# A change to a kernel

A Trainium2 kernel in raw Bass. Each change is traced through the code before it is run; then its result is given, and at the end why.

## The inputs

From the reference program:

~~~python
D_MODEL = 1024
BATCH = 1
SEQ = 512
DEPTH = 2
MIX_WIDTH = D_MODEL
POOL_WIDTH = MIX_WIDTH // 4
POOL_WINDOWS = (2, 4, 8, 16)
POOL_GROUPS = len(POOL_WINDOWS)
POOL_GROUP_DIM = POOL_WIDTH // POOL_GROUPS
HEAD_DIM = 64
ATTN_WIDTH = MIX_WIDTH - POOL_WIDTH
N_HEADS = ATTN_WIDTH // HEAD_DIM
DILATED_PATTERNS = ((128, 1), (512, 4), (2048, 16))
ROPE_THETA = 500000.0
ROPE_DIM = HEAD_DIM // 4
D_FF = 2816
IN_PROJ_WIDTH = POOL_WIDTH + 3 * ATTN_WIDTH
NORM_EPS = 1e-6
MASK_VALUE = -1e30
DEPTH_2 = 1
D_MIX = D_MODEL
D_A = D_MIX // 2
D_B = D_MIX - D_A
H_A = D_A // HEAD_DIM
H_B = D_B // HEAD_DIM
N_KV = 2
GQA = H_B // N_KV
D_KV = N_KV * HEAD_DIM
CHUNK = 128
CMP_BLOCK = 32
CMP_STRIDE = 16
CMP_HIDDEN = 256
SEL_BLOCK = 64
N_SELECT = 16
WINDOW = 512
Q_BLOCK = 128
N_GATES = 3
D_IN = 2 * D_A + D_B + 6 * D_KV + N_GATES * H_B
D_FF_2 = int(math.ceil(8 * D_MODEL / 3 / 256)) * 256
EPS = 1e-6
NEG = -1e30
FORCE = 1e4
_first_inputs = second_inputs
def setup_inputs(seed=0):
    out = dict(first_inputs(seed))
    for name, value in second_inputs(seed + 1).items():
        if name != "x":
            out[name + "_2"] = value
    return out
def setup_inputs(seed=0):
    import zlib
    import numpy as np
    out = dict(_drawn_inputs(seed))
    spreads = {}
    factors = {}
    for name, (base, spread) in spreads.items():
        noise = np.random.default_rng([zlib.crc32(name.encode()), seed]).standard_normal(out[name].shape)
        drawn = base * np.exp(spread * noise) if base else spread * noise
        out[name] = __import__('jax').numpy.asarray(drawn.astype(out[name].dtype))
    for name, factor in factors.items():
        out[name] = (out[name] * factor).astype(out[name].dtype)
    return out
~~~

## The kernel

This version passes the check below. Parts that the changes do not touch are left out, as marked.

~~~python
from contextlib import ExitStack
import numpy as np
import concourse.bass as bass
from concourse import mybir
F32 = mybir.dt.float32
F32R = mybir.dt.float32r
I32 = mybir.dt.int32
ALU = mybir.AluOpType
ACT = mybir.ActivationFunctionType
P = 128
T = 512
D = 1024
KT = D // P
DEPTH = 2
DFF = 2816
FT = DFF // P
NQ = T // P
HD = 64
EPS = 1e-6
SCALE = HD ** -0.5
NEG = -1e30
POOL_W = 256
PAIRS = 6
# ... lines 24 to 26 left out
NKV = 2
NCMP = (T - 32) // 16 + 1
CH = 256
NGATE = 24
SLABS = 16
U_FFN = 3 * FT
U_PROJ = 2 + 3 * PAIRS
U_OUT = KT
U_LAYER = 2 * U_FFN + U_PROJ + U_OUT
U_PROJ2 = 18
U_BLOCK2 = DEPTH * U_LAYER
U_ALL = U_BLOCK2 + U_PROJ2 + U_OUT + U_FFN
ORDER2 = [12, 13, 4, 5, 6, 7, 0, 1, 2, 3, 14, 16, 15, 17, 8, 9, 10, 11]
# ... lines 40 to 45 stand in the diff
    c = np.arange(T + 384)[None, :]
    d = c - 384 - p
    count = (np.abs(d) <= 64) * 1 + ((d % 4 == 0) & (np.abs(d) <= 256)) + (d % 16 == 0)
    band = np.where(count > 0, np.log(np.maximum(count, 1)) / SCALE, NEG)
# ... lines 50 to 54 left out
    for g, w in enumerate(WINDOWS):
        lo = np.maximum(pos - w // 2, 0)
# ... lines 57 to 67 left out
def build(nc, d):
    ctx = ExitStack()
    with ctx:
        def sem(name):
            return ctx.enter_context(nc.semaphore(name))
        def sb(name, shape, dt=F32, at=ctx):
            return at.enter_context(nc.sbuf_tensor(name, shape, dt))
        parts = ExitStack()
        xh = sb("xh", [P, KT, T], F32R, at=parts)
# ... lines 77 to 86 left out
        sq = sb("sq", [P, 4, T])
        rstd = sb("rstd", [P, T])
        ident = sb("ident", [P, P])
# ... lines 90 to 96 stand in the diff
        band = sb("band", [P, T + 384], at=block1)
        invcount = sb("invcount", [P, 2, T], at=block1)
# ... lines 99 to 108 stand in the diff
        ml1 = sb("ml1", [P, KT, T], F32R, at=mix1)
        vraw = sb("vraw", [P, T], at=mix1)
        qk = sb("qk", [P, 2, T], at=mix1)
        qs = sb("qs", [P, 2, 2, T], F32R, at=mix1)
        ks = sb("ks", [P, 2, 2, T], F32R, at=mix1)
# ... lines 114 to 128 left out
        acth = sb("acth", [P, FT, T], F32R, at=ffn)
        actl = sb("actl", [P, FT, T], F32R, at=ffn)
# ... lines 131 to 156 left out
        rstd2 = sb("rstd2", [P, T], at=mix2)
# ... lines 158 to 188 left out
        cden = sb("cden", [P, NQ], at=attn2)
        attn2.close()
# ... lines 191 to 197 stand in the diff
        pos_in = sem("pos_in")
        w1k_in = sem("w1k_in")
        w1v_in = sem("w1v_in")
        out_done = [sem(f"out_done{part}") for part in range(4)]
        split_begun = sem("split_begun")
        hi_split = sem("hi_split")
        split_done = sem("split_done")
        unit_used = sem("unit_used")
        x_done = sem("x_done")
        sq_done = sem("sq_done")
        sq_used = sem("sq_used")
        ss_done = sem("ss_done")
# ... lines 210 to 218 stand in the diff
        act_done = sem("act_done")
        acc_done = sem("acc_done")
        trig = sem("trig")
        trig_act = sem("trig_act")
        tables_done = sem("tables_done")
# ... lines 224 to 247 left out
        mh_done = sem("mh_done")
# ... lines 249 to 305 left out
        pv2_done = sem("pv2_done")
        hi2_done = sem("hi2_done")
# ... lines 308 to 335 stand in the diff
                sp.dma_start(dst[tuple([slice(None)] * len(dst.shape))], d[name]).then_inc(const2_in, 16)
            for half in range(2):
                sp.dma_start(w2k[:, :, HD * half:HD * half + HD], d["w2k_2"]).then_inc(const2_in, 16)
                sp.dma_start(bsb[HD * half:HD * half + HD, :, :],
                             d["bs_2"][half:half + 1].to_broadcast([HD, 4, P])).then_inc(const2_in, 16)
            sp.dma_start(w1[:, :, :], d["w1k_2"]).then_inc(w1k_in, 16)
            for e in range(2):
                load_pair((U_BLOCK2 // 4 + 1) * 2 + e, e, False)
            sp.wait_ge(hid_mm, 1)
            sp.dma_start(w1[:, :, :], d["w1v_2"]).then_inc(w1v_in, 16)
# ... lines 346 to 355 left out
        def _(pool):
            with pool.Fori(0, U_ALL // 4) as i:
                for e in range(2):
                    for h in range(2):
# ... lines 360 to 364 left out
                        src = raw[:, e, h, :].rearrange("p (k n) -> p k n", k=8)
# ... lines 366 to 368 left out
                        nc.gpsimd.tensor_tensor(wl[:, h, :, :], src, wh[:, h, :, :].bitcast(F32),
                                                ALU.subtract).then_inc(split_done, 1)
        @block.tensor
        def _(pe):
            pe.nop().then_inc(unit_used, 2)
            pe.nop().then_inc(tr_done, 4)
            pe.nop().then_inc(pv_done, 2)
            pe.nop().then_inc(tr2_done, 4)
            pe.nop().then_inc(pv2_done, 2)
            pe.nop().then_inc(ctr_done, 1)
            def split_product(bank, slot, k, rh, rl, start, stop):
# ... lines 380 to 394 stand in the diff
                def low(e):
                    for k in range(KT):
                        pe.wait_ge(xl_done, ready * 8 + (k + 1))
                        mm = nc.tensor.matmul(banks[e][:, :], wh[:, e, k, :], xl[:, k, :], start=False,
                                              stop=(k == KT - 1))
                    mm.then_inc(unit_used, 1)
                pe.wait_ge(split_done, u + 1)
                for k in range(KT):
                    pe.wait_ge(xh_done, ready * 8 + (k + 1))
                    high(0, k)
                pe.wait_ge(split_done, u + 2)
                for k in range(4):
                    high(1, k)
                low(0)
                for k in range(4, KT):
                    high(1, k)
                low(1)
            def unit_blocks(u, slot, bank, ks, hi=xh, lo=xl):
                for k in ks:
                    if k == 0:
                        pe.wait_ge(split_done, u + 1)
                    mm = split_product(bank[:, :], slot, k, hi[:, k, :], lo[:, k, :], k == 0, k == KT - 1)
                if ks[-1] == KT - 1:
                    mm.then_inc(unit_used, 1)
            def feed_forward(n, prep, ready, u0):
                first_units(ready, u0, B[0:2])
                unit_blocks(u0 + 2, 0, B[2], range(4))
                sum_of_sums(prep, B[7])
                unit_blocks(u0 + 2, 0, B[2], range(4, KT))
                unit_blocks(u0 + 3, 1, B[3], range(KT))
                with pe.Fori(1, FT // 2) as i:
# ... lines 426 to 451 stand in the diff
                unit_blocks(u0 + 2, 0, B[6], range(4))
                sum_of_sums(l * 3 + 1, B[7])
                unit_blocks(u0 + 2, 0, B[6], range(4, KT))
                for n, bank in ((3, B[3]), (4, B[4])):
                    unit_blocks(u0 + n, n % 2, bank, range(KT))
# ... lines 457 to 462 left out
                def pair_steps(j, e, more):
# ... lines 464 to 490 left out
                    def values(s):
# ... lines 492 to 497 left out
                        for kt in range(NQ):
                            mm = nc.tensor.matmul(B[7][:, c:c + HD], pt[:, s % 2, kt * P:(kt + 1) * P],
# ... lines 500 to 502 left out
                    for s in range(8):
# ... lines 504 to 508 left out
                        if s == 1:
                            pe.wait_ge(v_evac, pair + 1)
                            pe.wait_ge(ml_done, l * 8 + j + 1)
                            for kt in range(NQ):
                                tr = nc.tensor.transpose(B[6][:, kt * P:(kt + 1) * P],
                                                         vraw[:, kt * P:(kt + 1) * P], ident[:, :])
                            tr.then_inc(vt_done, 1)
                        if s in (2, 4) and not more:
                            t = s // 2 - 1
                            pe.wait_ge(pool_step, (l + 1) * POOL_OPS)
# ... lines 519 to 525 stand in the diff
                            turn(s - 2)
# ... lines 527 to 551 left out
                out_blocks(0, [KT - 1])
# ... lines 553 to 565 stand in the diff
                for k in range(KT):
                    o = B[0][0:NGATE, :]
                    nc.tensor.matmul(o, wgh[:, k, :], xh[:, k, :], start=(k == 0), stop=False)
                    nc.tensor.matmul(o, wgh[:, k, :], xl[:, k, :], start=False, stop=False)
                    mm = nc.tensor.matmul(o, wgl[:, k, :], xh[:, k, :], start=False, stop=(k == KT - 1))
                mm.then_inc(gate_mm, 1)
# ... lines 572 to 578 left out
            def sum_squares2(n, src, bank):
                for t in range(4):
                    pe.wait_ge(sq2_done, 4 * n + t + 1)
                    mm = nc.tensor.matmul(bank[:, :], ones[:, :], src[:, t, :], start=(t == 0), stop=(t == 3))
# ... lines 583 to 652 left out
            for n in range(2, U_PROJ2):
                if n >= 4:
                    pe.wait_ge(evac2, n - 3)
# ... lines 656 to 661 stand in the diff
            def turn2_(g, s):
# ... lines 663 to 671 left out
            def compressed_scores(g, hh):
                pe.wait_ge(cpt_done, g * 4 + (hh + 1))
                for i in range(NQ):
                    o = B[5][:, (NCMP + 1) * i:(NCMP + 1) * (i + 1)]
                    nc.tensor.matmul(o, qs2[:, hh, i * P:(i + 1) * P], kch[:, :], start=True, stop=False)
                    mm = nc.tensor.matmul(o, qs2[:, hh, i * P:(i + 1) * P], kcl[:, :], start=False, stop=True)
# ... lines 678 to 730 left out
            for m in range(2):
                unit_blocks(u0 + (U_PROJ2 + m), m % 2, B[m], range(4), mh2, ml2)
            for k in range(4, KT):
                pe.wait_ge(ml2_done, k + 1)
                unit_blocks(u0 + U_PROJ2, 0, B[0], [k], mh2, ml2)
# ... lines 736 to 768 stand in the diff
                    for e in range(2):
                        act.wait_ge(gu_evac, i * 4 + (n * 2 * FT + (2 * e + 1)))
                        nc.scalar.activation(gn[:, e, :], gn[:, e, :], ACT.Silu).then_inc(silu_done, 1)
# ... lines 772 to 782 left out
            def mixer1(l):
                high_q(l * PAIRS, 0)
                high_k(l * PAIRS, 0)
                def pair_steps(j, e, more):
# ... lines 787 to 792 left out
                    for s in range(8):
# ... lines 794 to 797 left out
                        nc.scalar.activation(sc[:, s % 4, :], sc[:, s % 4, :], ACT.Exp, bias=sneg[:, s:s + 1],
                                             scale=SCALE, accum_out=sden[:, c:c + 1]).then_inc(exp_done, 1)
# ... lines 800 to 805 left out
                        if s in (3, 5) and not more:
# ... lines 807 to 813 stand in the diff
                    copy_turn(7)
                    act.wait_ge(ot_done, pair + 1)
                with act.Fori(0, 2) as it:
                    for e in range(2):
                        pair_steps(it * 2 + e, e, True)
                        act.nop().then_inc(out_turn, 1)
                        nc.scalar.activation(mh1[:, bass.ds(it * 2 + (2 + e), 1), :].rearrange("p a t -> p (a t)"),
                                             B[6][:, :], ACT.Copy).then_inc(mh_done, 1)
# ... lines 822 to 843 stand in the diff
            def root_of(n):
                act.wait_ge(mean2, n + 1)
                nc.scalar.activation(rstd2[:, :], rstd2[:, :], ACT.Sqrt).then_inc(root2, 1)
            def hidden(which, bank):
# ... lines 848 to 907 left out
            with act.Fori(0, NKV) as g:
# ... lines 909 to 923 left out
                for s in range(16):
# ... lines 925 to 928 left out
                    for c in range(2):
                        src = sc2[:, s % 4, c, 0:n]
# ... lines 931 to 943 left out
            normed(2, oall, gu, 4)
# ... lines 945 to 951 stand in the diff
            V = nc.vector
            dve.nop().then_inc(t_done, 2)
            dve.nop().then_inc(ml_done, 1)
            dve.nop().then_inc(otok_done, 1)
# ... lines 956 to 1026 stand in the diff
                        dve.wait_ge(act_done, f + (n * FT - 1))
                    for j, dst in ((0, gn), (1, un)):
                        dve.wait_ge(unit_used, f * 2 + (ffn_unit[0] + (j + 3)))
                        V.tensor_tensor(dst[:, e, :], B[2 * e + j][:, :], rstd[:, :], ALU.mult)\
                            .then_inc(gu_evac, 1)
                def finish(f, e, at):
                    h, lo = acth[:, at, :], actl[:, at, :]
                    if not isinstance(at, int):
                        h, lo = h.rearrange("p a t -> p (a t)"), lo.rearrange("p a t -> p (a t)")
                    dve.wait_ge(gu_evac, f * 2 + (n * 2 * FT + 2))
                    dve.wait_ge(silu_done, f + (n * FT + 1))
                    V.tensor_tensor(h, gn[:, e, :], un[:, e, :], ALU.mult).then_inc(act_part, 1)
                    V.tensor_tensor(un[:, e, :], gn[:, e, :], un[:, e, :], ALU.mult).then_inc(act_part, 1)
                    dve.wait_ge(act_part, f * 2 + (n * 2 * FT + 2))
                    V.tensor_tensor(lo, un[:, e, :], h.bitcast(F32), ALU.subtract).then_inc(act_done, 1)
                evacuate(0, 0)
                evacuate(1, 1)
                finish(0, 0, 0)
                with dve.Fori(1, FT // 2) as i:
                    evacuate(i * 2, 0)
                    finish(i * 2 - 1, 1, bass.ds(i * 2 - 1, 1))
                    evacuate(i * 2 + 1, 1)
                    finish(i * 2, 0, bass.ds(i * 2, 1))
# ... lines 1050 to 1056 stand in the diff
                V.tensor_tensor(cosr[:, :], cos[:, :], rstd[:, :], ALU.mult).then_inc(pool_step, 1)
                V.tensor_tensor(sinr[:, :], sin[:, :], rstd[:, :], ALU.mult).then_inc(pool_step, 1)
                ps = l * POOL_OPS
                dve.wait_ge(pool_step, ps + 4)
                def rope(pair, which, u, bank, part=None):
                    n = pair * 2 + which
                    if part != 1:
                        dve.wait_ge(unit_used, u + 3)
                        V.tensor_tensor(ropet[:, 1, :], bank[:, :], cosr[:, :], ALU.mult).then_inc(rope_a, 1)
# ... lines 1066 to 1126 left out
                def pair_steps(j, e, more, pooled=False):
# ... lines 1128 to 1131 left out
                    for s in range(8):
# ... lines 1133 to 1148 left out
                        for n in range(len(pool_ops) * s // 8, len(pool_ops) * (s + 1) // 8) if pooled else ():
                            after, o, in0, in1, op = pool_ops[n]
                            dve.wait_ge(pool_step, ps + after)
                            V.tensor_tensor(o, in0, in1, op).then_inc(pool_step, 1)
# ... lines 1153 to 1159 stand in the diff
                        rope(pair + 1, 1, u + 1, B[1 - slot], 1)
                        low_k(pair + 1, 1 - e)
                    dve.wait_ge(exp_done, step0 + 8)
                    dve.wait_ge(otok_done, pair + 1)
                    V.reciprocal(srec[:, :], sden[:, :]).then_inc(rec_done, 1)
# ... lines 1165 to 1171 left out
                def output(done, at):
                    h, lo = mh1[:, at, :], ml1[:, at, :]
                    if not isinstance(at, int):
                        h, lo = h.rearrange("p a t -> p (a t)"), lo.rearrange("p a t -> p (a t)")
                    dve.wait_ge(mh_done, done)
                    V.tensor_tensor(lo, B[6][:, :], h.bitcast(F32), ALU.subtract).then_inc(ml_done, 1)
                with dve.Fori(0, 2) as it:
                    for e in range(2):
                        pair_steps(it * 2 + e, e, True)
                        output(l * 8 + it * 2 + (e + 1), bass.ds(it * 2 + (2 + e), 1))
                pair_steps(4, 0, True, True)
# ... lines 1183 to 1221 stand in the diff
            dve.wait_ge(wg_part, 1)
            V.tensor_tensor(wgl[:, :, :], wg[:, :, :], wgh[:, :, :].bitcast(F32), ALU.subtract).then_inc(wg_done, 1)
            V.tensor_tensor(wst[:, :, :], wst[:, :, :],
                            causal[:, :].rearrange("p (a n) -> p a n", a=1).to_broadcast([P, 8, P]), ALU.mult)\
                .then_inc(ws_done, 1)
            def bank(n):
                dve.wait_ge(unit_used, u0 + n + 3)
                return B[4 + n % 4]
            def scaled(n, dst, last):
                V.tensor_tensor(dst, bank(n)[:, :], rstd[:, :], ALU.mult).then_inc(last, 1)
# ... lines 1232 to 1237 left out
            def normalised_v():
# ... lines 1239 to 1259 left out
            def gated(t):
# ... lines 1261 to 1264 left out
                V.tensor_tensor(svt(t), B[2 * (t % 2)][:, :].rearrange("p (c n) -> p c n", c=NQ),
                                bsb[:, t:t + 1, :].to_broadcast([P, NQ, P]), ALU.add).then_inc(sv_add, 1)
                dve.wait_ge(sv_add, t + 1)
                V.tensor_tensor(gu[:, t, :], gu[:, t, :], shifted[:, t % 2, :], ALU.mult).then_inc(a_done, 1)
            def normed(n, src, base):
                for t in range(4):
                    V.scalar_tensor_tensor(src[:, t, :], src[:, t, :], vec2[:, n, t:t + 1], rstd2[:, :],
                                           ALU.mult, ALU.mult).then_inc(norm_mul, 1)
                for t in range(4):
                    dve.wait_ge(norm_mul, 4 * (n - 1) + t + 1)
                    dve.wait_ge(mh2_done, 4 * (n - 1) + t + 1)
# ... lines 1276 to 1282 stand in the diff
            halves = [0]
            for n in range(U_PROJ2):
# ... lines 1285 to 1422 left out
                normalise2(15)
                output2(1, g * 16 + 18)
# ... lines 1425 to 1437 stand in the diff
def lay_out(inputs):
    a = {k: np.asarray(v) for k, v in inputs.items()}
    def cols(w, c):
        return w[:, c:c + P].reshape(8, P, P).transpose(1, 0, 2)
    units = []
    def ffn(g, u, dn):
# ... lines 1444 to 1451 stand in the diff
        w = a["w_in"][l]
        pooled = [cols(w, 0), cols(w, P)]
# ... lines 1454 to 1464 left out
    for u, unit in enumerate(units):
# ... lines 1466 to 1473 left out
        "gains": tiles(np.stack([a["ffn1_norm"], a["mix_norm"], a["ffn2_norm"]], 1)),
        "gains2": tiles(np.stack([a["final_norm"], a["norm_mix_w_2"][0], a["norm_ffn_w_2"][0], a["final_norm_w_2"]])),
        "poolw": a["pool_w"].reshape(DEPTH, 2, P, HD).transpose(2, 0, 1, 3),
        "poolscale": tiles(a["pool_scale"]),
# ... lines 1478 to 1502 left out
~~~

## The check

Each version is built for the chip and then run in the instruction-level simulator with its race detector on. The run must end, and the outputs must be finite and agree with the reference within bounds. A version can fail by a data race, a semaphore race, a deadlock, NaN or inf, wrong values, a read of memory that it has not written, or a refusal by the build. The simulator fills memory that was never written with NaN and refuses most reads of bytes that still belong to an earlier tile.

## Change 1, to the kernel above

~~~diff
--- before.py
+++ after.py
@@ -40,6 +40,8 @@
 HEAD_ORDER = np.r_[0:8, 16:40, 8:16, 40:64]
 ROPE_READS = 5
 LAG2 = 3
+def down_bank(m):
+    return 4 + m % 4
 TILES2 = (3, 0, 2, 1)
 def shape_constants():
     p = np.arange(P)[:, None]
@@ -90,7 +92,7 @@
         ones = sb("ones", [P, P])
         gains = sb("gains", [P, DEPTH, 3, KT])
         gains2 = sb("gains2", [P, 4, KT])
-        gain = sb("gain", [P, 3, KT])
+        gain12 = sb("gain12", [P, KT])
         block1 = ExitStack()
         cos = sb("cos", [P, T], at=block1)
         sin = sb("sin", [P, T], at=block1)
@@ -99,10 +101,7 @@
         ropecol = sb("ropecol", [P, 4], at=block1)
         poolw = sb("poolw", [P, DEPTH, 2, HD], at=block1)
         poolscale = sb("poolscale", [P, DEPTH, 2], at=block1)
-        poolw_now = sb("poolw_now", [P, 2, HD], at=block1)
-        poolscale_now = sb("poolscale_now", [P, 2], at=block1)
         mix1 = ExitStack()
-        posi = sb("posi", [P, T], I32, at=mix1)
         cosr = sb("cosr", [P, T], at=mix1)
         sinr = sb("sinr", [P, T], at=mix1)
         mh1 = sb("mh1", [P, KT, T], F32R, at=mix1)
@@ -191,7 +190,7 @@
         mix2.close()
         B = [ctx.enter_context(nc.psum_tensor(f"bank{i}", [P, T], F32)) for i in range(8)]
         raw_in = [sem("raw_in0"), sem("raw_in1")]
-        x_in = [sem("x_in0"), sem("x_in1")]
+        x_in = [sem(f"x_in{part}") for part in range(4)]
         gains_in = sem("gains_in")
         const_in = sem("const_in")
         const2_in = sem("const2_in")
@@ -210,9 +209,10 @@
         xh_done = sem("xh_done")
         xl_done = sem("xl_done")
         mean_done = sem("mean_done")
+        both_means = sem("both_means")
         root_done = sem("root_done")
         rstd_done = sem("rstd_done")
-        layer_set = sem("layer_set")
+        gain12_set = sem("gain12_set")
         gu_evac = sem("gu_evac")
         silu_done = sem("silu_done")
         act_part = sem("act_part")
@@ -308,28 +308,25 @@
         lo2_done = sem("lo2_done")
         o2_done = sem("o2_done")
         fin_done = sem("fin_done")
-        N_CONST = 5
+        N_CONST = 7
         N_CONST2 = 14
         STAGED = 4
         LOW_PARTS = 7
-        LAYER_COPIES = 3
         block = ctx.enter_context(nc.Block())
         @block.sync
         def _(sp):
-            sp.dma_start(posi[:, :], d["positions"].to_broadcast([P, T])).then_inc(pos_in, 16)
-            sp.dma_start(ropecol[:, :], d["c_rope"]).then_inc(pos_in, 16)
-            sp.dma_start(x[:, 0:4, :], d["x"][:, 0:4, :]).then_inc(x_in[0], 16)
             def load_pair(pair, e, first):
                 if not first:
                     sp.wait_ge(split_done, pair * 2 - 2)
                 sp.dma_start(raw[:, e, :, :], d["stream"][pair]).then_inc(raw_in[e], 16)
             load_pair(0, 0, True)
-            sp.dma_start(x[:, 4:8, :], d["x"][:, 4:8, :]).then_inc(x_in[1], 16)
+            for part in range(4):
+                sp.dma_start(x[:, 2 * part:2 * part + 2, :], d["x"][:, 2 * part:2 * part + 2, :]).then_inc(x_in[part], 16)
             load_pair(1, 1, True)
             with sp.Fori(1, U_BLOCK2 // 4 + 1) as i:
                 for e in range(2):
                     load_pair(i * 2 + e, e, False)
-            sp.wait_ge(x_done, 8 * 8)
+            sp.wait_ge(x_done, 7 * 8)
             for dst, name in ((wst, "ws_2"), (causal, "c_causal"), (tri, "c_tri"), (cmpbias, "c_cmpbias"),
                               (cmpseen, "c_cmpseen"), (wg, "wg_2"), (gateb, "gate_b_2"), (vec2, "vec_2"),
                               (poscol, "pos_2"), (w2v, "w2v_2")):
@@ -380,15 +377,12 @@
                 mm = nc.tensor.matmul(bank, wh[:, slot, k, :], rh, start=start, stop=False)
                 mm = nc.tensor.matmul(bank, wh[:, slot, k, :], rl, start=False, stop=False)
                 return nc.tensor.matmul(bank, wl[:, slot, k, :], rh, start=False, stop=stop)
-            def square_sum(prep, m, bank):
-                pe.wait_ge(sq_done, prep * 8 + (m + 1))
-                nc.tensor.matmul(bank[:, :], ones[:, :], sq[:, m % 4, :], start=(m == 0), stop=(m == KT - 1))\
-                    .then_inc(sq_used, 1)
-            def sum_of_sums(prep, bank):
+            def sum_of_sums(prep, bank, sums=rstd):
                 pe.wait_ge(const_in, 16 * N_CONST)
                 pe.wait_ge(sq_used, prep * 8 + 12)
-                nc.tensor.matmul(bank[:, :], ones[:, :], rstd[:, :], start=True, stop=True).then_inc(ss_done, 1)
-            def first_units(ready, u, banks):
+                nc.tensor.matmul(bank[:, :], ones[:, :], sums[:, :], start=True, stop=True).then_inc(ss_done, 1)
+            def first_units(prep, u, banks):
+                ready = prep if prep < 8 else prep - 1
                 def high(e, k):
                     nc.tensor.matmul(banks[e][:, :], wh[:, e, k, :], xh[:, k, :], start=(k == 0), stop=False)
                     nc.tensor.matmul(banks[e][:, :], wl[:, e, k, :], xh[:, k, :], start=False, stop=False)
@@ -426,26 +420,21 @@
                     for j in range(4):
                         pe.wait_ge(gu_evac, i * 4 + (n * 2 * FT + (j - 3)))
                         unit_blocks(i * 4 + (u0 + j), j % 2, B[j], range(KT))
-                def down(f, f0, at, first, last):
-                    h, lo = acth[:, at, :], actl[:, at, :]
-                    if not isinstance(at, int):
-                        h, lo = h.rearrange("p a t -> p (a t)"), lo.rearrange("p a t -> p (a t)")
-                    pe.wait_ge(act_done, f + 1 + n * FT)
-                    pe.wait_ge(split_done, f + 1 + (u0 + 2 * FT))
-                    for m in ((4, 5, 6, 7, 0, 1, 2, 3) if first else range(KT)):
-                        if first and m == 0:
-                            pe.wait_ge(gu_evac, (n + 1) * (2 * FT))
-                        mm = split_product(B[m][:, :], f0 % 2, m, h, lo, first, last)
-                        if last and m < KT - 1:
+                for m in range(KT):
+                    if m >= 4:
+                        pe.wait_ge(x_done, (ready + 1) * 8 + (m - 3))
+                    for f in range(FT):
+                        unit, k = divmod(m * FT + f, KT)
+                        if m == 0:
+                            pe.wait_ge(act_done, f + 1 + n * FT)
+                        if k == 0:
+                            pe.wait_ge(split_done, unit + 1 + (u0 + 2 * FT))
+                        mm = split_product(B[down_bank(m)][:, :], unit % 2, k, acth[:, f, :], actl[:, f, :],
+                                           f == 0, f == FT - 1)
+                        if k == KT - 1:
+                            mm.then_inc(unit_used, 1)
+                        elif f == FT - 1:
                             mm.then_inc(acc_done, 1)
-                    mm.then_inc(unit_used, 1)
-                down(0, 0, 0, True, False)
-                down(1, 1, 1, False, False)
-                with pe.Fori(1, FT // 2 - 1) as i:
-                    for e in range(2):
-                        down(i * 2 + e, e, bass.ds(i * 2 + e, 1), False, False)
-                down(FT - 2, 0, FT - 2, False, False)
-                down(FT - 1, 1, FT - 1, False, True)
             def mixer1(l):
                 u0 = l * U_LAYER + U_FFN
                 first_units(l * 3 + 1, u0, B[0:2])
@@ -519,7 +508,7 @@
                             pe.wait_ge(proj_read, (l + 1) * U_PROJ)
                             pe.nop().then_inc(pe_turn, 1)
                             for h in (0, HD):
-                                mm = nc.tensor.matmul(B[t][h:h + HD, :], poolw_now[h:h + HD, t, :],
+                                mm = nc.tensor.matmul(B[t][h:h + HD, :], poolw[h:h + HD, l, t, :],
                                                       padded[h:h + HD, t, PAD:PAD + T], start=True, stop=True)
                             mm.then_inc(poolmm_done, 1)
                         if s >= 2:
@@ -553,13 +542,12 @@
                 out_blocks(1, range(4, KT))
                 for m in range(2, KT):
                     out_blocks(m, range(KT))
-            with pe.Fori(0, DEPTH) as l:
+            for l in range(DEPTH):
                 feed_forward(l * 2, l * 3, l * 3, l * U_LAYER)
                 mixer1(l)
                 feed_forward(l * 2 + 1, l * 3 + 2, l * 3 + 2, l * U_LAYER + (U_FFN + U_PROJ + U_OUT))
-            for m in range(KT):
-                square_sum(6, m, B[0])
             u0 = U_BLOCK2
+            pe.wait_ge(x_done, 6 * 8 + 6)
             first_units(6, u0, B[4:6])
             def gate_products():
                 pe.wait_ge(wg_done, 1)
@@ -656,6 +644,7 @@
                 unit_blocks(u0 + n, n % 2, B[4 + n % 4], range(4))
                 if n == 2:
                     sum_of_sums(7, B[0])
+                    sum_of_sums(7, B[1], cos)
                 unit_blocks(u0 + n, n % 2, B[4 + n % 4], range(4, KT))
                 for product in between.get(n, ()):
                     product()
@@ -736,33 +725,26 @@
             unit_blocks(u0 + (U_PROJ2 + 1), 1, B[1], range(4, KT), mh2, ml2)
             for m in range(2, KT):
                 unit_blocks(u0 + (U_PROJ2 + m), m % 2, B[m], range(KT), mh2, ml2)
-            feed_forward(4, 8, 7, u0 + (U_PROJ2 + U_OUT))
-            for m in range(KT):
-                square_sum(9, m, B[0])
+            feed_forward(4, 8, 8, u0 + (U_PROJ2 + U_OUT))
+            sum_of_sums(9, B[0])
         @block.scalar
         def _(act):
-            for dst, name in ((gains, "gains"), (poolw, "poolw"), (poolscale, "poolscale")):
-                act.dma_start(dst[tuple([slice(None)] * len(dst.shape))], d[name]).then_inc(gains_in, 16)
-            for dst, name in ((ones, "c_ones"), (ident, "c_ident"), (gains2, "gains2"), (band, "c_band"),
-                              (invcount, "c_invcount")):
-                act.dma_start(dst[tuple([slice(None)] * len(dst.shape))], d[name]).then_inc(const_in, 16)
+            act.dma_start(gains[:, :, :, :], d["gains"]).then_inc(gains_in, 16)
             act.nop().then_inc(pte_done, 2)
             act.nop().then_inc(pte2_done, 2)
             act.nop().then_inc(cpt_done, 1)
-            def squares(prep, m):
-                act.wait_ge(x_done, prep * 8 + (m + 1))
-                act.wait_ge(sq_used, prep * 8 + (m + 1))
-                nc.scalar.activation(sq[:, m % 4, :], x[:, m, :], ACT.Square).then_inc(sq_done, 1)
-            def root(prep):
+            def squares(at, src, scale=1.0):
+                act.wait_ge(sq_used, at + 1)
+                nc.scalar.activation(sq[:, at % 4, :], src, ACT.Square, scale=scale).then_inc(sq_done, 1)
+            def root(prep, of=rstd):
                 act.wait_ge(mean_done, prep + 1)
-                nc.scalar.activation(rstd[:, :], rstd[:, :], ACT.Sqrt).then_inc(root_done, 1)
+                nc.scalar.activation(of[:, :], of[:, :], ACT.Sqrt).then_inc(root_done, 1)
             def prepare(prep, gains_of):
                 for m in range(KT):
                     act.wait_ge(x_done, prep * 8 + (m + 1))
                     nc.scalar.activation(xh[:, m, :], x[:, m, :], ACT.Identity, scale=gains_of(m))\
                         .then_inc(xh_done, 1)
-                for m in range(KT):
-                    squares(prep, m)
+                    squares(prep * 8 + m, x[:, m, :])
                 root(prep)
             def feed_forward(n):
                 with act.Fori(0, FT // 2) as i:
@@ -807,7 +789,7 @@
                             t = (s - 3) // 2
                             act.wait_ge(poolmm_done, l * 2 + (t + 1))
                             nc.scalar.activation(mh1[:, t, :], B[t][:, :], ACT.Identity,
-                                                 scale=poolscale_now[:, t:t + 1]).then_inc(mh_done, 1)
+                                                 scale=poolscale[:, l, t:t + 1]).then_inc(mh_done, 1)
                     copy_turn(6)
                     if more:
                         high_k(pair + 1, 1 - e)
@@ -822,22 +804,36 @@
                 for j in (4, 5):
                     pair_steps(j, j % 2, j == 4)
                     nc.scalar.activation(mh1[:, 2 + j, :], B[6][:, :], ACT.Copy).then_inc(mh_done, 1)
-            act.wait_ge(trig, 4)
-            nc.scalar.activation(sin[:, :], sin[:, :], ACT.Sin).then_inc(trig_act, 1)
-            act.wait_ge(trig, 7)
-            nc.scalar.activation(cos[:, :], cos[:, :], ACT.Sin).then_inc(trig_act, 1)
-            with act.Fori(0, DEPTH) as l:
-                act.wait_ge(layer_set, (l + 1) * LAYER_COPIES)
-                prepare(l * 3, lambda m: gain[:, 0, m:m + 1])
+            def angles():
+                act.wait_ge(trig, 4)
+                nc.scalar.activation(sin[:, :], sin[:, :], ACT.Sin).then_inc(trig_act, 1)
+                act.wait_ge(trig, 7)
+                nc.scalar.activation(cos[:, :], cos[:, :], ACT.Sin).then_inc(trig_act, 1)
+            act.wait_ge(gains_in, 16)
+            for l in range(DEPTH):
+                prepare(l * 3, lambda m: gains[:, l, 0, m:m + 1])
+                if l == 0:
+                    for dst, name in ((ones, "c_ones"), (ident, "c_ident"), (gains2, "gains2"), (band, "c_band"),
+                                      (invcount, "c_invcount"), (poolw, "poolw"), (poolscale, "poolscale")):
+                        act.dma_start(dst[tuple([slice(None)] * len(dst.shape))], d[name]).then_inc(const_in, 16)
+                    act.dma_start(sin[:, :].bitcast(I32), d["positions"].to_broadcast([P, T])).then_inc(pos_in, 16)
+                    act.dma_start(ropecol[:, :], d["c_rope"]).then_inc(pos_in, 16)
                 feed_forward(l * 2)
-                prepare(l * 3 + 1, lambda m: gain[:, 1, m:m + 1])
+                if l == 0:
+                    angles()
+                prepare(l * 3 + 1, lambda m: gains[:, l, 1, m:m + 1])
                 mixer1(l)
-                prepare(l * 3 + 2, lambda m: gain[:, 2, m:m + 1])
+                prepare(l * 3 + 2, lambda m: gains[:, l, 2, m:m + 1])
                 feed_forward(l * 2 + 1)
+            act.wait_ge(gain12_set, 1)
             for m in range(KT):
-                squares(6, m)
+                act.wait_ge(x_done, 6 * 8 + (m + 1))
+                nc.scalar.activation(xh[:, m, :], x[:, m, :], ACT.Identity, scale=gain12[:, m:m + 1])\
+                    .then_inc(xh_done, 1)
+                squares(6 * 8 + 2 * m, x[:, m, :])
+                squares(6 * 8 + 2 * m + 1, x[:, m, :], gains2[:, 0, m:m + 1])
             root(6)
-            prepare(7, lambda m: gains2[:, 1, m:m + 1])
+            root(7, rstd2)
             def gelu(n, buf):
                 act.wait_ge(gelu_in, n + 1)
                 nc.scalar.activation(buf, buf, ACT.Gelu_apprx_tanh).then_inc(gelu_done, 1)
@@ -945,7 +941,8 @@
             prepare(8, lambda m: gains2[:, 2, m:m + 1])
             feed_forward(4)
             for m in range(KT):
-                squares(9, m)
+                act.wait_ge(x_done, 9 * 8 + (m + 1))
+                squares(9 * 8 + m, x[:, m, :])
             root(9)
         @block.vector
         def _(dve):
@@ -956,71 +953,74 @@
             dve.nop().then_inc(sq_used, 4)
             dve.nop().then_inc(t2_done, 4)
             dve.nop().then_inc(o2_done, 1)
-            dve.wait_ge(pos_in, 32)
-            TURN = 6.283185307179586
-            C1 = 6.28125
-            C2 = 2029 / 2 ** 20
-            C3 = TURN - C1 - C2
-            MAGIC = 12582912.0
-            PI = 3.1415925
-            a, k = sin, cos
-            V.tensor_copy(a[:, :], posi[:, :]).then_inc(trig, 1)
-            dve.wait_ge(trig, 1)
-            V.tensor_scalar(a[:, :], a[:, :], ropecol[:, 0:1], None, ALU.mult).then_inc(trig, 1)
-            dve.wait_ge(trig, 2)
-            V.tensor_scalar(k[:, :], a[:, :], 1.0 / TURN, MAGIC, ALU.mult, ALU.add).then_inc(tables_done, 1)
-            dve.wait_ge(tables_done, 1)
-            V.tensor_scalar(k[:, :], k[:, :], -MAGIC, None, ALU.add).then_inc(tables_done, 1)
-            for n, c in enumerate((C1, C2, C3)):
-                dve.wait_ge(tables_done, 2 + n)
-                V.scalar_tensor_tensor(a[:, :], k[:, :], -c, a[:, :], ALU.mult, ALU.add).then_inc(tables_done, 1)
-            dve.wait_ge(tables_done, 5)
-            V.tensor_scalar(a[:, :], a[:, :], PI, -PI, ALU.min, ALU.max).then_inc(trig, 1)
-            dve.wait_ge(trig, 3)
-            V.tensor_scalar(k[:, :], a[:, :], TURN / 4, None, ALU.add).then_inc(trig, 1)
-            dve.wait_ge(trig, 4)
-            V.tensor_scalar(cosr[:, :], k[:, :], PI, -TURN, ALU.is_gt, ALU.mult).then_inc(trig, 1)
-            dve.wait_ge(trig, 5)
-            V.tensor_tensor(k[:, :], k[:, :], cosr[:, :], ALU.add).then_inc(trig, 1)
-            dve.wait_ge(trig, 6)
-            V.tensor_scalar(k[:, :], k[:, :], PI, -PI, ALU.min, ALU.max).then_inc(trig, 1)
-            for half in range(2):
-                dve.wait_ge(x_in[half], 16)
-                dve.nop().then_inc(x_done, KT // 2)
-            dve.wait_ge(gains_in, 16 * 3)
-            dve.wait_ge(trig_act, 2)
-            V.tensor_scalar(cos[:, :], cos[:, :], ropecol[:, 1:2], ropecol[:, 2:3], ALU.mult, ALU.add)\
-                .then_inc(tables_done, 1)
-            V.tensor_scalar(sin[:, :], sin[:, :], ropecol[:, 3:4], None, ALU.mult).then_inc(tables_done, 1)
-            dve.wait_ge(tables_done, 7)
-            def inverse_rms(prep, bank):
+            def angles():
+                dve.wait_ge(pos_in, 32)
+                TURN = 6.283185307179586
+                C1 = 6.28125
+                C2 = 2029 / 2 ** 20
+                C3 = TURN - C1 - C2
+                MAGIC = 12582912.0
+                PI = 3.1415925
+                a, k = sin, cos
+                V.tensor_copy(a[:, :], sin[:, :].bitcast(I32)).then_inc(trig, 1)
+                dve.wait_ge(trig, 1)
+                V.tensor_scalar(a[:, :], a[:, :], ropecol[:, 0:1], None, ALU.mult).then_inc(trig, 1)
+                dve.wait_ge(trig, 2)
+                V.tensor_scalar(k[:, :], a[:, :], 1.0 / TURN, MAGIC, ALU.mult, ALU.add).then_inc(tables_done, 1)
+                dve.wait_ge(tables_done, 1)
+                V.tensor_scalar(k[:, :], k[:, :], -MAGIC, None, ALU.add).then_inc(tables_done, 1)
+                for n, c in enumerate((C1, C2, C3)):
+                    dve.wait_ge(tables_done, 2 + n)
+                    V.scalar_tensor_tensor(a[:, :], k[:, :], -c, a[:, :], ALU.mult, ALU.add).then_inc(tables_done, 1)
+                dve.wait_ge(tables_done, 5)
+                V.tensor_scalar(a[:, :], a[:, :], PI, -PI, ALU.min, ALU.max).then_inc(trig, 1)
+                dve.wait_ge(trig, 3)
+                V.tensor_scalar(k[:, :], a[:, :], TURN / 4, None, ALU.add).then_inc(trig, 1)
+                dve.wait_ge(trig, 4)
+                V.tensor_scalar(rstd[:, :], k[:, :], PI, -TURN, ALU.is_gt, ALU.mult).then_inc(trig, 1)
+                dve.wait_ge(trig, 5)
+                V.tensor_tensor(k[:, :], k[:, :], rstd[:, :], ALU.add).then_inc(trig, 1)
+                dve.wait_ge(trig, 6)
+                V.tensor_scalar(k[:, :], k[:, :], PI, -PI, ALU.min, ALU.max).then_inc(trig, 1)
+                dve.wait_ge(trig_act, 2)
+                V.tensor_scalar(cos[:, :], cos[:, :], ropecol[:, 1:2], ropecol[:, 2:3], ALU.mult, ALU.add)\
+                    .then_inc(tables_done, 1)
+                V.tensor_scalar(sin[:, :], sin[:, :], ropecol[:, 3:4], None, ALU.mult).then_inc(tables_done, 1)
+                dve.wait_ge(tables_done, 7)
+            def invert(of, prep):
+                dve.wait_ge(root_done, prep + 1)
+                V.reciprocal(of[:, :], of[:, :]).then_inc(rstd_done, 1)
+                dve.wait_ge(rstd_done, prep + 1)
+            def inverse_rms(prep, number, bank):
+                dve.wait_ge(ss_done, number + 1)
                 V.tensor_scalar(rstd[:, :], bank[:, :], 1.0 / D, EPS, ALU.mult, ALU.add).then_inc(mean_done, 1)
-                dve.wait_ge(root_done, prep + 1)
-                V.reciprocal(rstd[:, :], rstd[:, :]).then_inc(rstd_done, 1)
-                dve.wait_ge(rstd_done, prep + 1)
-            def norm(prep, number, bank):
-                dve.wait_ge(sq_done, prep * 8 + 2)
-                V.tensor_tensor(rstd[:, :], sq[:, 0, :], sq[:, 1, :], ALU.add).then_inc(sq_used, 2)
-                for m in range(2, KT):
-                    dve.wait_ge(sq_done, prep * 8 + (m + 1))
-                    dve.wait_ge(sq_used, prep * 8 + (m + 4))
-                    V.tensor_tensor(rstd[:, :], rstd[:, :], sq[:, m % 4, :], ALU.add).then_inc(sq_used, 1)
-                dve.wait_ge(ss_done, number + 1)
-                inverse_rms(prep, bank)
+                invert(rstd, prep)
+            def add_squares(at, to, first):
+                dve.wait_ge(sq_done, at + 1)
+                if first:
+                    V.tensor_copy(to[:, :], sq[:, at % 4, :]).then_inc(sq_used, 1)
+                else:
+                    dve.wait_ge(sq_used, at + 4 - (to is cos))
+                    V.tensor_tensor(to[:, :], to[:, :], sq[:, at % 4, :], ALU.add).then_inc(sq_used, 1)
             def low_part(ready, m, g):
                 dve.wait_ge(xh_done, ready * 8 + (m + 1))
                 V.scalar_tensor_tensor(xl[:, m, :], x[:, m, :], g, xh[:, m, :].bitcast(F32), ALU.mult, ALU.subtract)\
                     .then_inc(xl_done, 1)
-            def update(m, factor, sem_, value):
+            def update(m, factor, bank, sem_, value):
                 dve.wait_ge(sem_, value)
-                V.scalar_tensor_tensor(x[:, m, :], B[m][:, :], factor, x[:, m, :], ALU.mult, ALU.add)\
+                V.scalar_tensor_tensor(x[:, m, :], B[bank][:, :], factor, x[:, m, :], ALU.mult, ALU.add)\
                     .then_inc(x_done, 1)
-            def updates(factor, done, ready=None, g=None, behind=KT):
-                for m in range(KT + behind):
+            def updates(factor, done, after, bank=lambda m: m):
+                for m in range(KT + 1):
                     if m < KT:
-                        update(m, factor, *done(m))
-                    if g is not None and m >= behind:
-                        low_part(ready, m - behind, g(m - behind))
+                        update(m, factor, bank(m), *done(m))
+                    if m > 0:
+                        after(m - 1)
+            def prepared(prep, ready, g):
+                def after(m):
+                    low_part(ready, m, g(m))
+                    add_squares(prep * 8 + m, rstd, m == 0)
+                return after
             def feed_forward(n):
                 def evacuate(f, e):
                     if not isinstance(f, int):
@@ -1050,7 +1050,12 @@
                 finish(FT - 1, 1, FT - 1)
             ffn_unit = [0]
             def down_done(n, u0):
-                return lambda m: (acc_done, n * 7 + (m + 1)) if m < KT - 1 else (unit_used, u0 + (U_FFN + 2))
+                def done(m):
+                    unit, k = divmod(m * FT + FT - 1, KT)
+                    if k == KT - 1:
+                        return unit_used, u0 + (2 * FT + unit + 3)
+                    return acc_done, n * 6 + (m + 1 if m < 3 else m)
+                return done
             def mixer1(l):
                 u0 = l * U_LAYER + U_FFN
                 dve.wait_ge(const_in, 16 * N_CONST)
@@ -1153,7 +1158,7 @@
                         if s in (4, 6) and not more:
                             t = s // 2 - 2
                             dve.wait_ge(mh_done, l * 8 + (t + 6))
-                            V.scalar_tensor_tensor(ml1[:, t, :], B[t][:, :], poolscale_now[:, t:t + 1],
+                            V.scalar_tensor_tensor(ml1[:, t, :], B[t][:, :], poolscale[:, l, t:t + 1],
                                                    mh1[:, t, :].bitcast(F32), ALU.mult, ALU.subtract)\
                                 .then_inc(ml_done, 1)
                     if more:
@@ -1183,39 +1188,56 @@
                 output(l * 8 + 5, 6)
                 pair_steps(5, 1, False)
                 output(l * 8 + 8, 7)
-            with dve.Fori(0, DEPTH) as l:
-                V.tensor_copy(gain[:, :, :], gains[:, bass.ds(l, 1), :, :].rearrange("p a n k -> p (a n) k"))\
-                    .then_inc(layer_set, 1)
-                V.tensor_copy(poolw_now[:, :, :], poolw[:, bass.ds(l, 1), :, :].rearrange("p a n k -> p (a n) k"))\
-                    .then_inc(layer_set, 1)
-                V.tensor_copy(poolscale_now[:, :], poolscale[:, bass.ds(l, 1), :].rearrange("p a n -> p (a n)"))\
-                    .then_inc(layer_set, 1)
-                dve.wait_ge(layer_set, (l + 1) * LAYER_COPIES)
-                for m in range(KT):
-                    low_part(l * 3, m, gain[:, 0, m:m + 1])
-                norm(l * 3, l * 3, B[7])
-                ffn_unit[0] = l * U_LAYER
+            for part in range(4):
+                dve.wait_ge(x_in[part], 16)
+                dve.nop().then_inc(x_done, 2)
+            dve.wait_ge(gains_in, 16)
+            first = prepared(0, 0, lambda m: gains[:, 0, 0, m:m + 1])
+            for m in range(KT):
+                first(m)
+            for l in range(DEPTH):
+                uf, uo = l * U_LAYER, l * U_LAYER + (U_FFN + U_PROJ)
+                inverse_rms(l * 3, l * 3, B[7])
+                ffn_unit[0] = uf
                 feed_forward(l * 2)
-                updates(0.5, down_done(l * 2, l * U_LAYER), l * 3 + 1, lambda m: gain[:, 1, m:m + 1])
+                if l == 0:
+                    angles()
+                updates(0.5, down_done(l * 2, uf), prepared(l * 3 + 1, l * 3 + 1, lambda m: gains[:, l, 1, m:m + 1]),
+                        down_bank)
                 V.memset(padded[:, :, :], 0.0).then_inc(pool_step, 1)
                 V.memset(win[:, :, :], 0.0).then_inc(pool_step, 1)
-                norm(l * 3 + 1, l * 3 + 1, B[7])
+                inverse_rms(l * 3 + 1, l * 3 + 1, B[7])
                 mixer1(l)
-                uo = l * U_LAYER + (U_FFN + U_PROJ)
-                updates(1.0, lambda m: (unit_used, uo + (m + 3)), l * 3 + 2, lambda m: gain[:, 2, m:m + 1], 1)
-                norm(l * 3 + 2, l * 3 + 2, B[7])
-                ffn_unit[0] = l * U_LAYER + (U_FFN + U_PROJ + U_OUT)
+                updates(1.0, lambda m: (unit_used, uo + (m + 3)),
+                        prepared(l * 3 + 2, l * 3 + 2, lambda m: gains[:, l, 2, m:m + 1]))
+                inverse_rms(l * 3 + 2, l * 3 + 2, B[7])
+                ffn_unit[0] = uo + U_OUT
                 feed_forward(l * 2 + 1)
-                updates(0.5, down_done(l * 2 + 1, l * U_LAYER + (U_FFN + U_PROJ + U_OUT)))
-            dve.wait_ge(sq_used, 7 * 8 + 4)
-            inverse_rms(6, B[0])
-            for m in range(KT):
-                V.scalar_tensor_tensor(x[:, m, :], x[:, m, :], gains2[:, 0, m:m + 1], rstd[:, :], ALU.mult, ALU.mult)\
-                    .then_inc(x_done, 1)
-            for m in range(KT):
-                dve.wait_ge(x_done, 8 * 7 + m + 1)
-                low_part(6, m, gains2[:, 1, m:m + 1])
-            norm(7, 6, B[0])
+                if l < DEPTH - 1:
+                    updates(0.5, down_done(l * 2 + 1, uo + U_OUT),
+                            prepared(l * 3 + 3, l * 3 + 3, lambda m: gains[:, l + 1, 0, m:m + 1]), down_bank)
+            V.tensor_tensor(gain12[:, :], gains2[:, 0, :], gains2[:, 1, :], ALU.mult).then_inc(gain12_set, 1)
+            dve.wait_ge(gain12_set, 1)
+            def twice_normed(m):
+                low_part(6, m, gain12[:, m:m + 1])
+                add_squares(6 * 8 + 2 * m, rstd, m == 0)
+                add_squares(6 * 8 + 2 * m + 1, cos, m == 0)
+            updates(0.5, down_done(3, uo + U_OUT), twice_normed, down_bank)
+            dve.wait_ge(ss_done, 7)
+            V.tensor_scalar(rstd2[:, :], B[0][:, :], 1.0 / D, EPS, ALU.mult, ALU.add).then_inc(both_means, 1)
+            dve.wait_ge(ss_done, 8)
+            V.tensor_scalar(rstd[:, :], B[1][:, :], 1.0 / D, None, ALU.mult).then_inc(both_means, 1)
+            dve.wait_ge(both_means, 2)
+            V.scalar_tensor_tensor(rstd[:, :], rstd2[:, :], EPS, rstd[:, :], ALU.mult, ALU.add).then_inc(mean_done, 1)
+            dve.wait_ge(mean_done, 7)
+            dve.nop().then_inc(mean_done, 1)
+            invert(rstd, 6)
+            def residual():
+                invert(rstd2, 7)
+                for m in range(KT):
+                    V.scalar_tensor_tensor(x[:, m, :], x[:, m, :], gains2[:, 0, m:m + 1], rstd2[:, :], ALU.mult,
+                                           ALU.mult).then_inc(x_done, 1)
+                dve.wait_ge(x_done, 8 * 8)
             u0 = U_BLOCK2
             dve.wait_ge(const2_in, 16 * N_CONST2)
             V.tensor_copy(wgh[:, :, :], wg[:, :, :]).then_inc(wg_part, 1)
@@ -1276,7 +1298,7 @@
                     V.tensor_tensor(ml2[:, base + t, :], src[:, t, :], mh2[:, base + t, :].bitcast(F32), ALU.subtract)\
                         .then_inc(ml2_done, 1)
             beside = {
-                6: [gate_sums], 7: [normalised_v], 9: [compressed_keys], 10: [compressed_values, gate_columns],
+                4: [residual], 6: [gate_sums], 7: [normalised_v], 9: [compressed_keys], 10: [compressed_values, gate_columns],
                 11: [lambda: gated(0)], 12: [lambda: gated(1)], 13: [lambda: gated(2), lambda: gated(3)],
                 15: [lambda: inverse_rms2(1, B[0], 512), lambda: normed(1, gu, 0)],
             }
@@ -1425,13 +1447,12 @@
             inverse_rms2(2, B[5], 512)
             normed(2, oall, 4)
             uo = U_BLOCK2 + U_PROJ2
-            updates(1.0, lambda m: (unit_used, uo + m + 3), 7, lambda m: gains2[:, 2, m:m + 1], 1)
-            norm(8, 7, B[7])
+            updates(1.0, lambda m: (unit_used, uo + m + 3), prepared(8, 7, lambda m: gains2[:, 2, m:m + 1]))
+            inverse_rms(8, 8, B[7])
             ffn_unit[0] = uo + U_OUT
             feed_forward(4)
-            updates(1.0, down_done(4, uo + U_OUT))
-            dve.wait_ge(sq_used, 10 * 8 + 4)
-            inverse_rms(9, B[0])
+            updates(1.0, down_done(4, uo + U_OUT), lambda m: add_squares(9 * 8 + m, rstd, m == 0), down_bank)
+            inverse_rms(9, 9, B[0])
             for m in range(KT):
                 V.scalar_tensor_tensor(x[:, m, :], x[:, m, :], gains2[:, 3, m:m + 1], rstd[:, :], ALU.mult, ALU.mult)\
                     .then_inc(fin_done, 1)
@@ -1444,8 +1465,8 @@
         for f in range(FT):
             units.append(cols(g, f * P))
             units.append(cols(u, f * P))
-        for f in range(FT):
-            units.append(dn[f * P:(f + 1) * P].reshape(P, 8, P))
+        blocks = dn.reshape(FT, P, KT, P).transpose(2, 0, 1, 3).reshape(FT, KT, P, P)
+        units.extend(blocks.transpose(0, 2, 1, 3))
     turned = np.r_[HEAD_ORDER, HD + HEAD_ORDER]
     for l in range(DEPTH):
         ffn(a["ffn1_w_gate"][l], a["ffn1_w_up"][l], a["ffn1_w_down"][l])
~~~

### Trace

1. The diff, in order.
- `down_bank(m)`: banks 4 to 7 for the down products.
- `gain` is replaced by `gain12`; `poolw_now`, `poolscale_now` and `posi` are removed.
- `x_in` goes from two semaphores to four; `both_means` and `gain12_set` are new, `layer_set` is gone; `N_CONST` goes 5 to 7.
- Sync: `positions` and `ropecol` loads leave, x is loaded in four parts, and the const2 loads wait for `x_done` 7*8.
- PE: `square_sum` goes, `sum_of_sums` takes `sums`, the down product runs block by block, layers are unrolled, and a second sum comes from `cos` into B[1].
- Scalar: only `gains` is loaded at the start; seven constants and the positions are issued after the first `prepare`; `angles` moves; prep 6 and 7 are reworked.
- Vector: `angles`, `add_squares`, `prepared`, `twice_normed` and `residual`, plus new counts in `down_done`.
- Host: the down weights are packed in a new order.

2. Down packing. Block index is m*22+f, and `divmod(m * FT + f, KT)` gives unit and k. The total is 8*22 = 176 = 22*8. First trip m=0, f=0: unit 0, k 0. Middle m=3, f=21: index 87, unit 10, k 7. Last m=7, f=21: index 175, unit 21, k 7. The host array, transposed to [m, f, row, col] and reshaped to (22, 8, P, P), holds the same index; `transpose(0, 2, 1, 3)` puts the row on partitions as `wh[:, slot, k, :]` needs. `u0` is even in each call (66, 20 and 8 make up the offsets), so `unit % 2` is the slot. This closes.

3. Counts of the down product. At f=21, k is 5, 3, 1, 7, 5, 3, 1, 7 for m=0..7, so `acc_done` rises six times, for m=0,1,2,4,5,6. `n * 6 + (m + 1 if m < 3 else m)` gives 1,2,3,4,5,6 for n=0. For m=3 and m=7, `unit_used` must be 2 initial + u0 + 44 + unit + 1, which is `u0 + (2 * FT + unit + 3)`. These agree.

4. Is a bank overwritten before its update has read it? m=4 returns to bank 4 and waits `x_done` for (ready+1)*8+1, the update of m=0. At the entry to block 2, `pe.wait_ge(x_done, 6 * 8 + 6)` covers m=4 and 5 in banks 4 and 5. Units 2 and 3 use banks 6 and 7, behind `xh_done` for all eight k in `first_units`, and each of those follows `x_done` up to 56. Closed.

5. Ring of squares. `sq_used` starts at 4. Writing index `at` needs the add of at-4, so `at + 1`; `act.wait_ge(sq_used, at + 1)` matches. Prep 6 takes indices 48 to 63, prep 8 takes 64 to 71, prep 9 takes 72 to 79. `prep * 8 + 12` gives 12 for prep 0, 68 for prep 7 and 84 for prep 9, each the full count. The relaxed wait for `cos` is at+3, which covers the add two earlier, the last to the same buffer. Closed.

6. Who loads the constants before their first read? The first reader is PE in `feed_forward(0, 0, 0, 0)`: `sum_of_sums(prep, B[7])` begins with `pe.wait_ge(const_in, 16 * N_CONST)`, now 112, and then reads `ones`. The seven increments of 16 all come from the loop over `ones`, `ident`, `gains2`, `band`, `invcount`, `poolw`, `poolscale` on the scalar queue. That loop sits under `if l == 0:` after the call `prepare(l * 3, ...)`. Does that call return without the sum?

7. The body of `prepare(0, ...)` is eight Identity activations, eight `squares`, then `root(prep)`. `root(0)` begins with `act.wait_ge(mean_done, 1)`. The printed increments of `mean_done` are in `inverse_rms` and at the later prep 6. `inverse_rms(0, 0, B[7])` on the vector engine first executes `dve.wait_ge(ss_done, 1)`. `ss_done` is raised by the matmul in `sum_of_sums`, behind the `const_in` wait of step 6.

8. The states, run by hand.
- Sync delivers x, `x_done` reaches 8, and `gains_in` reaches 16.
- ACT writes `xh` and the squares; DVE makes `xl` and sums the squares, so `sq_used` reaches 12.
- PE passes `first_units` and the first half of unit 2, then waits for `const_in` 112 with the semaphore at 0.
- DVE waits for `ss_done` 1 at 0.
- ACT waits for `mean_done` 1 at 0, in front of the DMA starts.

The loop is PE on `const_in`, ACT on `mean_done`, DVE on `ss_done`, and back to PE.

9. Could another increment open it? The scalar engine's opening nops raise `pte_done`, `pte2_done` and `cpt_done`; PE's raise `unit_used` and the transpose and value counts; none of the printed vector ones raises `ss_done` or `mean_done`. The old scalar block issued the constants before any wait; the removed lines are those that broke the loop. The count 16*7 equals the seven moved loads exactly, so no other loader is expected. The Trainium skill's architecture page says each engine has its own instruction stream and meets the others only through semaphores, so ACT cannot reach the DMA starts past its unmet wait.

10. Remaining places, briefly. `angles` reads the positions through `sin` after `pos_in` 32, also behind the same block. `gain12` is set before ACT reads it, by `gain12_set`. The const2 loads now start at `x_done` 56 while `cos` is still being summed; whether they overlap `cos` depends on allocations left out, and it comes far later. Nothing printed shows an operand that the build would refuse; the new PSUM reads on the vector engine take one PSUM input each.

11. Ranking. The loop of steps 6 to 8 is certain on every schedule and is met in the first feed-forward, before any output and before the possible overlap in step 10. The forecast is a hang: the constants are issued behind a wait that itself needs them.

Verdict before the run: it deadlocks (chance of passing: 3 in 100).

### Result

The version deadlocked.

~~~text
DeadlockException: Deadlock detected!
simulate(): machine quiescent with 8 timeline(s) still parked — deadlock:
  Core 0: PE waits for ACT, ACT waits for DVE, DVE waits for PE.
  The program has branches, so an instruction said to be still to come may never run.
  Core 0: PE is stuck at I-295 (EventSemaphore, just before kernel.py:383): const_in (Sem107) is 0 and must be >= 112. ACT I-8273 (DMACopy, kernel.py:818) would add 16, but comes 1 instruction after I-8272, where ACT is stuck; 6 more instructions would add to it.
  Core 0: ACT is stuck at I-8272 (Activation, kernel.py:741): mean_done (Sem126) is 0 and must be >= 1. DVE I-9658 (TensorScalarPtr, kernel.py:996) would add 1, but DVE is stuck at it; 9 more instructions would add to it.
  Core 0: DVE is stuck at I-9658 (TensorScalarPtr, kernel.py:996): ss_done (Sem123) is 0 and must be >= 1. PE I-296 (Matmult, kernel.py:383) would add 1, but comes 1 instruction after I-295, where PE is stuck; 9 more instructions would add to it.
  Core 0: SP is stuck at I-12567 (FusedRegOps, just before kernel.py:321): split_done (Sem118) is 4 and must be >= 6. PL I-174 (TensorTensor, kernel.py:366) adds 1 on each pass of its loop, and PL is stuck in that loop at I-171; 3 more instructions would add to it.
  Core 0: PL is stuck at I-171 (EventSemaphore, just before kernel.py:363): unit_used (Sem119) is 4 and must be >= 5. PE I-308 (Matmult, kernel.py:379) would add 1, but comes 13 instructions after I-295, where PE is stuck; 217 more 
~~~

## Trying a fix

Step 8 found it: PE lacks `const_in` 112 at I-295, ACT lacks `mean_done` 1 at I-8272, DVE lacks `ss_done` 1 at I-9658. ACT's DMA I-8273 follows that wait. The repair issues all nine loads between the first squares and `root(0)`, keeping them behind the activations.

~~~diff
--- before.py
+++ after.py
@@ -746,4 +746,10 @@
                         .then_inc(xh_done, 1)
                     squares(prep * 8 + m, x[:, m, :])
+                if prep == 0:
+                    for dst, name in ((ones, "c_ones"), (ident, "c_ident"), (gains2, "gains2"), (band, "c_band"),
+                                      (invcount, "c_invcount"), (poolw, "poolw"), (poolscale, "poolscale")):
+                        act.dma_start(dst[tuple([slice(None)] * len(dst.shape))], d[name]).then_inc(const_in, 16)
+                    act.dma_start(sin[:, :].bitcast(I32), d["positions"].to_broadcast([P, T])).then_inc(pos_in, 16)
+                    act.dma_start(ropecol[:, :], d["c_rope"]).then_inc(pos_in, 16)
                 root(prep)
             def feed_forward(n):
@@ -813,10 +819,4 @@
             for l in range(DEPTH):
                 prepare(l * 3, lambda m: gains[:, l, 0, m:m + 1])
-                if l == 0:
-                    for dst, name in ((ones, "c_ones"), (ident, "c_ident"), (gains2, "gains2"), (band, "c_band"),
-                                      (invcount, "c_invcount"), (poolw, "poolw"), (poolscale, "poolscale")):
-                        act.dma_start(dst[tuple([slice(None)] * len(dst.shape))], d[name]).then_inc(const_in, 16)
-                    act.dma_start(sin[:, :].bitcast(I32), d["positions"].to_broadcast([P, T])).then_inc(pos_in, 16)
-                    act.dma_start(ropecol[:, :], d["c_rope"]).then_inc(pos_in, 16)
                 feed_forward(l * 2)
                 if l == 0:
~~~

The eight squares need only x, the gains and the adds of DVE, so ACT reaches the loads without PE. Seven increments then give `const_in` 112 and two give `pos_in` 32, with no count changed. The remaining risk is what the hang hid: `cos` holds sums while the const2 loads may start at `x_done` 56, and `rstd2` is written before the second sum is waited for. Both rest on left-out allocations. A pass is somewhat more likely than not. Chance of passing: 62 in 100.

The patched version passed the check.

The patched version passed, which confirms that the loads' place before `root(0)` opens the loop; it was not run on a chip. The patch cures the fault: the `const_in` wait still guards `ones`, and every load stays behind the first activations, so no part of the change is given up. The forecast's doubts about `cos` and `rstd2` were guesses at left-out allocations; the check met no such fault. The check showed no other place that needs mending.

## Why change 1 failed

The rule comes from the code and the message: a semaphore wait holds its engine's later instructions, so a DMA start must not stand behind a wait whose producer needs, directly or through other engines, the data it loads. Before the change the scalar block issued the constants before any wait. A chip would hang too; the Trainium skill's debugging page lists an unsatisfiable set of dependencies or semaphore waits as a cause of hangs.

The trace in hindsight. The forecast was right, and steps 6 to 8 decided it. In step 2 the list of offsets leaves out `U_PROJ2`, 18, which enters `u0` in the fifth call, but 18 is even too and the conclusion stands. Step 10's doubt about `cos` against the const2 loads rested on allocations left out. The patched version touches neither the `x_done` wait nor `cos`, and it passed, so the check found no fault there.

To carry over. When loads are moved later on an engine's queue, list the waits in front of their new place and follow each back to its producer, and on through the waits in front of that producer on other engines, to see whether the chain reaches one of the moved loads.
